# A change to a kernel

A Trainium2 kernel in raw Bass. Each change is traced through the code before it is run; then its result is given, and at the end why.

## The inputs

From the reference program:

~~~python
D_MODEL = 1024
BATCH = 1
SEQ = 1024
DEPTH = 1
DEC_BATCH = 8
DEC_SEQ = 1
PAST_LEN = 4096
PAGE_SIZE = 128
SWA_CONFIGS = ((128, 1), (512, 4), (2048, 16))
N_SWA_GROUPS = 3
SWA_HEADS = 8
SWA_HEAD_DIM = 64
SWA_WIDTH = N_SWA_GROUPS * SWA_HEADS * SWA_HEAD_DIM
SWA_OUT = SWA_HEADS * SWA_HEAD_DIM
SWA_BLOCK = 128
DN_HEADS = 8
DN_DK = 128
DN_DV = 128
DN_CONV = 4
DN_CONV_DIM = DN_HEADS * (2 * DN_DK + DN_DV)
DN_CHUNK = 64
N_EXPERT_GROUPS = 4
EXPERTS_PER_GROUP = 8
N_EXPERTS = N_EXPERT_GROUPS * EXPERTS_PER_GROUP
TOP_K_IN_GROUP = 2
D_EXPERT = 512
MOE_BLOCK = 128
EPS = 1e-6
IN_SIZES = (SWA_WIDTH, SWA_WIDTH, SWA_WIDTH, DN_CONV_DIM, DN_HEADS, DN_HEADS, DN_HEADS * DN_DV, D_MODEL, D_MODEL)
IN_WIDTH = 3 * SWA_WIDTH + DN_CONV_DIM + 2 * DN_HEADS + DN_HEADS * DN_DV + 2 * D_MODEL
kernel_name = "dilated_swa_gdn_hmoe_step"
~~~

The reference program's inputs, by name, type and shape:

~~~text
x_prompt: float32 [1, 1024, 1024]
x_sample: float32 [8, 1, 1024]
cache_swa0_kv: float32 [1, 8, 128, 2, 8, 64]
cache_swa1_kv: float32 [1, 8, 512, 2, 8, 64]
cache_swa2_kv: float32 [1, 8, 2048, 2, 8, 64]
state_dn_conv: float32 [1, 8, 3, 3072]
state_dn_S: float32 [1, 8, 8, 128, 128]
ln1_g: float32 [1, 1024]
w_in: float32 [1, 1024, 10768]
q_norm_g: float32 [1, 3, 64]
k_norm_g: float32 [1, 3, 64]
dn_conv_w: float32 [1, 4, 3072]
dn_a_log: float32 [1, 8]
dn_dt_bias: float32 [1, 8]
dn_norm_g: float32 [1, 128]
w_out_a: float32 [1, 512, 1024]
w_out_b: float32 [1, 1024, 1024]
w_o: float32 [1, 1024, 1024]
ln2_g: float32 [1, 1024]
w_rg: float32 [1, 1024, 4]
b_rg: float32 [1, 4]
w_re: float32 [1, 1024, 32]
b_re: float32 [1, 32]
w_e_gate: float32 [1, 32, 1024, 512]
w_e_up: float32 [1, 32, 1024, 512]
w_e_down: float32 [1, 32, 512, 1024]
~~~

## The kernel

This version passes the check below. Parts that the changes do not touch are left out, as marked.

~~~python
from contextlib import ExitStack
import concourse.bass as bass
from concourse import mybir
F32 = mybir.dt.float32
BF16 = mybir.dt.bfloat16
I32 = mybir.dt.int32
U32 = mybir.dt.uint32
ALU = mybir.AluOpType
ACT = mybir.ActivationFunctionType
AX = mybir.AxisListType
P = 128
D = 1024
KD = D // P
SEQ = 1024
NB = 8
TOK = SEQ + NB
NT = SEQ // P
EPS = 1e-6
# ... lines 19 to 21 left out
DNH, DK = 8, 128
# ... lines 23 to 30 left out
NE, NGE, EPG = 32, 4, 8
# ... lines 32 to 39 left out
class Chain:
    def __init__(self, eng, sem):
        self.eng, self.sem, self.n = eng, sem, 0
    def __call__(self, ins):
        self.n += 1
        ins.then_inc(self.sem, 1)
        self.eng.wait_ge(self.sem, self.n)
def bcast(ap, shape):
    return ap.to_broadcast(shape)
# ... lines 49 to 77 left out
    before = [j for j in range(n) if SLOTS[j] == SLOTS[n]]
# ... lines 79 to 87 left out
    elif kind in ("ga", "gb"):
# ... lines 89 to 106 left out
    step = Chain(pool, m.pool_step)
# ... lines 108 to 110 left out
    step(nc.gpsimd.affine_select(out=m.ident, in_=m.ident, compare_op=ALU.not_equal, fill=1.0, base=0,
                                 pattern=[[-1, P]], channel_multiplier=1))
# ... lines 113 to 115 left out
    step = Chain(dve, m.parity_ready)
# ... lines 117 to 125 left out
    step = Chain(pool, m.mask_step)
    step(nc.gpsimd.memset(m.mask_band, 0.0))
    yield
    step(nc.gpsimd.affine_select(out=m.triu, in_=m.ones, compare_op=ALU.is_ge, fill=0.0, base=0,
                                 pattern=[[1, P]], channel_multiplier=-1))
    yield
    step(nc.gpsimd.affine_select(out=m.mask_band[:, 0:P], in_=m.mask_band[:, 0:P],
                                 compare_op=ALU.is_ge, fill=NEG, base=0,
                                 pattern=[[1, P]], channel_multiplier=-1))
    yield
    step(nc.gpsimd.affine_select(out=m.mask_band[:, P:2 * P], in_=m.mask_band[:, P:2 * P],
                                 compare_op=ALU.is_ge, fill=NEG, base=0,
                                 pattern=[[-1, P]], channel_multiplier=1))
# ... lines 139 to 144 left out
    step(nc.gpsimd.affine_select(out=m.scratch_mask[:, 0:P], in_=m.scratch_mask[:, 0:P],
                                 compare_op=ALU.is_ge, fill=NEG, base=0,
                                 pattern=[[1, P]], channel_multiplier=-1))
# ... lines 148 to 152 left out
def stage_norm1(nc, m):
    tiles = [(t, P) for t in range(NT)] + [(NT, NB)]
    XB = 4
    with ExitStack() as ctx:
# ... lines 157 to 165 left out
        with nc.Block() as block:
# ... lines 167 to 192 left out
            def _(pool):
                build_constants(nc, m, pool)
                masks = build_masks(nc, m, pool)
                for t, n in tiles:
# ... lines 197 to 200 left out
                    nc.gpsimd.tensor_scalar(s[:, 1:2], s[:, 0:1], 1.0 / D, EPS, ALU.mult, ALU.add).then_inc(rstd_step, 1)
# ... lines 202 to 234 left out
def stage_attention(nc, m):
# ... lines 236 to 244 left out
    with ExitStack() as ctx:
        def sb(name, shape, dt=F32):
            return ctx.enter_context(nc.sbuf_tensor("at_" + name, shape, dt))[:]
# ... lines 248 to 273 left out
        S = semaphores(nc, m, "at", "q_projected k_projected v_projected q_squared k_squared q_summed k_summed "
                       "q_rstd k_rstd q_scaled k_scaled q_normed k_normed v_copied q_turned k_turned qT_ready "
                       "kT_ready scores_ready masked max_ready probs_ready probs_turned pT_ready heads_done o_ready "
                       "q_mean k_mean gain_landed")
# ... lines 278 to 299 left out
        with nc.Block() as block:
# ... lines 301 to 368 left out
            def _(pe):
# ... lines 370 to 435 left out
                def scores(a, hp):
                    g, t = prompt[a]
                    first = P * (not has_prev(g, t))
                    if 4 * a + hp >= 2:
                        pe.wait_ge(S["masked"], 4 * a + hp - 1)
                    for blk in range(first // P, 2):
                        for h in range(2):
                            own = slice(64 * h, 64 * h + 64)
# ... lines 444 to 473 left out
                def turn_k(n):
                    a = number[jobs[n]]
                    pe.wait_ge(S["k_normed"], n + 1)
                    if a >= 1:
                        pe.wait_ge(S["masked"], 4 * a)
# ... lines 479 to 524 left out
            def _(dve):
                def mask_and_max(a, hp):
# ... lines 527 to 532 left out
                    first = P * (not has_prev(g, t))
                    mask = m.mask_pair if g == 2 else m.mask_band[:, first:2 * P]
                    nc.vector.tensor_tensor(prob[:, hp % 2, :, first:2 * P], sps[:, hp % 2, :, first:2 * P],
                                            bcast(mask.unsqueeze(1), [P, 2, 2 * P - first]), ALU.add
                                            ).then_inc(S["masked"], 1)
                    dve.wait_ge(S["masked"], 4 * a + hp + 1)
                    nc.vector.tensor_reduce(orow[:, a % 2, HW + 2 * hp:HW + 2 * hp + 2], prob[:, hp % 2, :, first:2 * P],
                                            AX.X, ALU.max, negate=True).then_inc(S["max_ready"], 1)
                def copy_pT(a, hp):
                    g, t = prompt[a]
                    first = P * (not has_prev(g, t))
# ... lines 544 to 589 left out
                def sample_cols(g):
                    dve.wait_ge(R["exp_done"], g + 1)
                    for w, col in enumerate((d_top[:, 0:1], d_top[:, 1:2], d_prob[:, P:P + 1])):
                        ins = nc.vector.tensor_scalar(d_cols[:, w, :], of_h, col, None, ALU.mult)
                    ins.then_inc(R["cols_ready"], 1)
# ... lines 595 to 625 left out
                def square_sum(n, which):
# ... lines 627 to 630 left out
                    nc.vector.tensor_reduce(stat[banded(t, w), w, 0, :],
                                            sq[banded(t, w), w, :].rearrange("p (h e) -> p h e", h=NH),
                                            AX.X, ALU.add).then_inc(S[which + "_summed"], 1)
# ... lines 634 to 678 left out
            def _(act):
# ... lines 680 to 694 left out
                def exps(a, hp):
                    g, t = prompt[a]
                    first = P * (not has_prev(g, t))
# ... lines 698 to 705 left out
                for att, nxt in steps:
# ... lines 707 to 727 left out
                    if att:
                        act.wait_ge(S["heads_done"], 4 * a + 4)
                        nc.scalar.activation(orow[:, a % 2, 0:HW], po[:, :], ACT.Copy).then_inc(S["o_ready"], 1)
            @block.gpsimd
            def _(pool):
                for n, (g, t) in enumerate(jobs):
                    r = rows(t)
                    for which in "kq":
                        w = "qk".index(which)
                        own = stat[banded(t, w), w]
# ... lines 738 to 743 left out
                        nc.gpsimd.tensor_tensor(own[:, 2, :], own[:, 1, :], m.minus_half[banded(t, w), 0:NH],
# ... lines 745 to 756 left out
def stage_deltanet(nc, m):
    G3, C3 = 3, TOK // 3
    NC = NT
    with ExitStack() as ctx:
        def sb(name, shape, dt=F32):
            return ctx.enter_context(nc.sbuf_tensor("dn_" + name, shape, dt))[:]
        work, at = m.ring[:, 0:3, :].rearrange("p a b -> p (a b)"), [0]
        def carve(n):
            at[0] += n
            return work[:, at[0] - n:at[0]]
        cm = carve(2 * 4 * TOK).rearrange("p (a w t) -> p a w t", a=2, w=4)
        raw = carve(TOK + 3)
# ... lines 769 to 784 stand in the diff
        qs = sb("qs", [P, P])
        st_o = sb("st_o", [P, 3, NC])
        gate = sb("gate", [P, 6, NT + 1, DNH])
        beta, egc, neg_egc, kd, gcp, neg_gc, egt = (sb(x, [P, NC, DNH]) for x in
                                                    ("beta", "egc", "neg_egc", "kd", "gcp", "neg_gc", "egt"))
        bankp = [ctx.enter_context(nc.psum_tensor(f"dn_p{i}", [P, 512], F32))[:] for i in range(3)]
        x = [ctx.enter_context(nc.psum_tensor(f"dn_x{i}", [P, 4, P], F32))[:] for i in range(5)]
        baT = sqs[:, 0:2 * P + NB]
# ... lines 793 to 806 stand in the diff
        S_stored = [semaphore(nc, m, f"dn_S_stored{i}") for i in range(2)]
        for h in range(DNH):
            m.last_use[m.plan.index(("dn", h))] = (S["projected"], 12 * (h + 1))
# ... lines 810 to 812 left out
        def half(t, u):
            return t[:, 4 * u:4 * u + 4]
        def items_upto(slot):
            return -(-ITEMS * (slot + 1) // 24)
        with nc.Block() as block:
            @block.sync
            def _(sp):
# ... lines 820 to 824 left out
                for h in range(DNH):
# ... lines 826 to 833 left out
                    if h >= 1:
                        sp.wait_ge(S["S_ready"], NC * h)
                        sp.dma_start(m.p_S[h - 1], S_[:, (h - 1) % 2, :]).then_inc(S_stored[(h - 1) % 2], 16)
                sp.wait_ge(S["S_ready"], NC * DNH)
# ... lines 838 to 841 left out
            def _(pe):
# ... lines 843 to 851 left out
                def turn_ba():
                    pe.wait_ge(S["ba_kept"], 4)
                    for i in range(2):
                        nc.tensor.transpose(x[1][:, i, :], baT[:, i * P:(i + 1) * P], m.ident)
                    nc.tensor.transpose(x[1][0:NB, 2, 0:16], baT[0:16, 2 * P:2 * P + NB], m.ident[0:16, 0:16]
                                        ).then_inc(S["ba_turned"], 1)
                def turn_conv():
                    pe.wait_ge(S["rows_landed"], 32)
                    for cw in range(24):
                        mm = nc.tensor.transpose(conv_ps[cw // 16][:, cw % 16, 0:28], conv_rows[:, cw * P:(cw + 1) * P],
                                                 m.ident[0:28, 0:28])
                    mm.then_inc(S["conv_turned"], 1)
                def gate_sums():
# ... lines 865 to 867 left out
                    nc.tensor.matmul(x[2][:, 0, 0:64], m.ones, g, start=True, stop=True).then_inc(S["gc_done"], 1)
                beginnings = {0: turn_ba, 3: turn_conv, 6: gate_sums}
                def own(t, c):
                    return t[:, c * P:(c + 1) * P]
                def project(h, part, j, weights):
                    i = W_ORDER.index(part)
                    if i == 0 and j == 2 and h >= 2:
# ... lines 875 to 882 stand in the diff
                        mm = nc.tensor.matmul(bankp[j][:, 0:C3], weights[:, k, WPOS[part], :],
                                              m.hT[:, k, j * C3:(j + 1) * C3], start=(k == 0), stop=(k == KD - 1))
                        if k == KD - 1:
# ... lines 886 to 896 stand in the diff
                def key_products(h, u):
                    k = cm[:, h % 2, 1]
                    pe.wait_ge(S["silu_done"], 3 * h + 1)
                    if u:
                        pe.wait_ge(S["U_ready"], 2 * h + 1)
                    elif h:
                        pe.wait_ge(S["Tt_updated"], 12 * h)
                        pe.wait_ge(S["M_copied"], 12 * h)
                    else:
                        pe.wait_ge(S["gates_ready"], 1)
                    for c in range(4):
                        mm = nc.tensor.matmul(x[2][:, c, :], own(k, 4 * u + c), own(k, 4 * u + c), start=True, stop=True)
# ... lines 909 to 917 left out
                        mm.then_inc(S["R_done"], 1)
                        yield
# ... lines 920 to 926 stand in the diff
                    weights = chunk(pe, m, "dn", h).rearrange("p (k w n) -> p k w n", k=KD, w=4)
                    for part in ("k", "q"):
# ... lines 929 to 946 left out
                def turn_keys_values(h, i):
                    src, u = cm[:, h % 2, 1 if i < 2 else 2], i % 2
                    if i >= 2:
                        pe.wait_ge(S["silu_done"], 3 * h + 3)
                        pe.wait_ge(S["aT_ready"], 2 * h + u + 1)
                    elif h:
                        pe.wait_ge(S["S_ready"], NC * h)
                    for c in range(4):
                        mm = nc.tensor.transpose(side_bank[u][:, c, :], own(src, 4 * u + c), m.ident)
                    mm.then_inc(S["kv_turned"], 1)
                def query_products(h, u):
                    q, k = (cm[:, h % 2, w] for w in range(2))
                    pe.wait_ge(S["kv_ready"], 4 * h + u + 1)
                    for c in range(4):
                        mm = nc.tensor.matmul(side_bank[u][:, c, :], own(k, 4 * u + c), own(q, 4 * u + c),
                                              start=True, stop=True)
                    mm.then_inc(S["QK_done"], 1)
                def turn_o(h, u):
                    pe.wait_ge(S["o_scaled"], h + 1)
                    if h + 1 < DNH:
                        pe.wait_ge(S["kv_ready"], 4 * (h + 1) + u + 3)
                    for c in range(4):
# ... lines 969 to 1001 stand in the diff
                        elif lev < 3:
                            query_products(h, lev - 1)
                        elif lev == 3:
                            turn_keys_values(h, 2)
                            turn_keys_values(h, 3)
# ... lines 1007 to 1012 stand in the diff
                    state = S_[:, h % 2, :]
                    if point == 0:
                        if c:
                            pe.wait_ge(S["S_ready"], n)
                        else:
# ... lines 1018 to 1021 left out
                            pe.wait_ge(S["aT_ready"], 2 * (h + 1))
                        nc.tensor.matmul(ks_ps, k, state, start=True, stop=True).then_inc(S["ks_done"], 1)
                        if n:
                            pe.wait_ge(S["o_added"], n)
                        if c == 0:
                            pe.wait_ge(S["Tt_updated"], 12 * (h + 1))
# ... lines 1028 to 1034 stand in the diff
                        pe.wait_ge(S["qs_scaled"], n + 1)
                        nc.tensor.matmul(o2_ps, aT[:, c, :], vn, start=True, stop=True).then_inc(S["o2_done"], 1)
                for h in range(-1, DNH):
# ... lines 1038 to 1040 left out
                    for c in range(NC):
# ... lines 1042 to 1054 left out
            def _(act):
# ... lines 1056 to 1068 left out
                def evacuate(h, part, j):
# ... lines 1070 to 1072 left out
                    if part == "z":
                        ins = nc.scalar.activation(cm[:, h % 2, 3, j * C3:(j + 1) * C3], bank, ACT.Silu)
                    else:
# ... lines 1076 to 1080 left out
                        ins = nc.scalar.activation(raw[:, 3 + j * C3:3 + (j + 1) * C3], bank, ACT.Copy)
                    ins.then_inc(S["evac_act"], 1)
# ... lines 1083 to 1086 left out
                def square(h, part):
# ... lines 1088 to 1091 left out
                    elif h:
                        act.wait_ge(S["TMt_done"], 12 * h)
                    nc.scalar.activation(sqs, cm[:, h % 2, WPOS[part], :], ACT.Square).then_inc(S["squared"], 1)
                def exponentiate(h, u):
                    act.wait_ge(S["gates_ready"], 1)
                    act.wait_ge(S["R_done"], 2 * h + u + 1)
                    if h:
                        act.wait_ge(S["aT_ready"], 2 * h)
                    for c in range(4 * u, 4 * u + 4):
                        nc.scalar.activation(decay[:, c, :], x[u][:, c % 4, :], ACT.Exp,
# ... lines 1102 to 1109 stand in the diff
                            act.wait_ge(S["M_done"], 12 * h + 2 * lev + u + 1)
                            if lev:
# ... lines 1112 to 1124 stand in the diff
                def recur(h, c, point):
                    n = NC * h + c
                    if point == 0:
                        act.wait_ge(S["qs_done"], n + 1)
                        if n:
                            act.wait_ge(S["o_added"], n)
                        nc.scalar.activation(qs, qs_ps, ACT.Copy, scale=egc[:, c, h:h + 1]
                                             ).then_inc(S["qs_scaled"], 1)
                    elif point == 1:
                        act.wait_ge(S["v_done"], n + 1)
                        if n:
                            act.wait_ge(S["o2_done"], n)
                        nc.scalar.activation(vn, v_ps, ACT.Copy, scale=weight[:, h % 2, c:c + 1]
                                             ).then_inc(S["vn_copied"], 1)
                def beside(h, slot):
                    if slot in (2, 4, 6):
                        evacuate(h, "k", slot // 2 - 1)
                    elif slot == 10:
# ... lines 1143 to 1146 left out
                    elif slot == 12:
# ... lines 1148 to 1180 left out
            def _(dve):
# ... lines 1182 to 1210 left out
                for a, n in ((0, 16), (1, 8)):
                    c = slice(16 * a, 16 * a + n)
# ... lines 1213 to 1221 left out
                step(nc.vector.tensor_tensor(kd, gt, gcp, ALU.subtract))
                nc.vector.tensor_copy(beta, m.beta_all[:, 0:NT]).then_inc(S["gates_stepped"], 1)
                dve.wait_ge(S["act_gates"], 8)
# ... lines 1225 to 1230 stand in the diff
                    n = 3 * h + i
                    if tap == 1:
                        dve.wait_ge(S["tap0"], n + 1)
                    else:
                        dve.wait_ge(S["tapped"], 2 * n + tap - 1)
                    ins = nc.vector.scalar_tensor_tensor(out=conv[:, 0:SEQ], in0=raw[:, tap:tap + SEQ],
                                                         scalar=m.conv_w[:, cw, tap:tap + 1], in1=conv[:, 0:SEQ],
                                                         op0=ALU.mult, op1=ALU.add)
                    if tap < 3:
                        ins.then_inc(S["tapped"], 1)
# ... lines 1241 to 1243 left out
                    for j in range(3):
                        ins = nc.vector.scalar_tensor_tensor(out=new, in0=m.conv_state[:, cw, :, j],
                                                             scalar=m.conv_w[:, cw, j:j + 1], in1=new,
                                                             op0=ALU.mult, op1=ALU.add)
                        if j < 2:
                            step(ins)
# ... lines 1250 to 1263 stand in the diff
                                            ).then_inc(S["weight_ready"], 1)
# ... lines 1265 to 1271 stand in the diff
                        ins = nc.vector.scalar_tensor_tensor(out=U_[:, c, :], in0=x[2][:, c - 4 * u, :],
                                                             scalar=weight[:, h % 2, c:c + 1], in1=decay[:, c, :],
# ... lines 1274 to 1283 stand in the diff
                            20: ("v", 1), 21: ("v", 2), 22: ("v", 3)}
                    if slot == 12:
                        keep_sums(h, 0)
                    elif slot == 19:
                        keep_sums(h, 1)
                    elif slot in taps:
# ... lines 1290 to 1292 left out
                    elif slot in (15, 18):
                        first_Tt(h, slot // 18)
                def keep_keys_values(h, i):
                    u = i % 2
                    dve.wait_ge(S["kv_turned"], 4 * h + i + 1)
                    if i < 2:
                        ins = nc.vector.tensor_tensor(half(Kdec, u), side_bank[u],
                                                      half(bcast(kd[:, :, h:h + 1], [P, NC, P]), u), ALU.mult)
                    else:
                        dve.wait_ge(S["root_ready"], h + 1)
                        ins = nc.vector.tensor_tensor(half(Vt, u), side_bank[u],
                                                      half(bcast(root_nk.unsqueeze(2), [P, NC, P]), u), ALU.mult)
                    ins.then_inc(S["kv_ready"], 1)
                def keep_queries(h, u):
                    dve.wait_ge(S["QK_done"], 2 * h + u + 1)
                    nc.vector.tensor_tensor(half(aT, u), side_bank[u], half(decay, u), ALU.mult
                                            ).then_inc(S["aT_ready"], 1)
# ... lines 1310 to 1315 left out
                def sum_o(h):
                    dve.wait_ge(S["o_squared"], h + 1)
                    nc.vector.tensor_reduce(st_o[:, 0, :], o_sq, AX.X, ALU.add).then_inc(S["o_summed"], 1)
                def scale_o(h):
                    dve.wait_ge(S["o_rstd"], h + 1)
                    nc.vector.tensor_tensor(o_all, o_all, bcast(st_o[:, 2, :].unsqueeze(2), [P, NC, P]), ALU.mult
                                            ).then_inc(S["o_scaled"], 1)
                def levels(h):
# ... lines 1324 to 1331 stand in the diff
                            if h:
# ... lines 1333 to 1343 stand in the diff
                            keep_o(h - 1, 1)
                def recur(h, c, point):
                    n = NC * h + c
                    state = S_[:, h % 2, :]
                    if point == 0:
                        dve.wait_ge(S["ks_done"], n + 1)
                        nc.vector.scalar_tensor_tensor(out=X, in0=ks_ps, scalar=neg_egc[:, c, h:h + 1],
                                                       in1=Vt[:, c, :], op0=ALU.mult, op1=ALU.add
                                                       ).then_inc(S["X_ready"], 1)
                    elif point == 2:
# ... lines 1354 to 1357 left out
                        dve.wait_ge(S["o2_done"], n + 1)
                        dve.wait_ge(S["qs_scaled"], n + 1)
                        nc.vector.tensor_tensor(o_all[:, c, :], o2_ps, qs, ALU.add).then_inc(S["o_added"], 1)
                for h in range(-1, DNH):
# ... lines 1362 to 1366 left out
                    for c in range(NC):
# ... lines 1368 to 1374 left out
                    else:
                        sum_o(h)
                        scale_o(h)
                        dve.wait_ge(S["evac_act"], 12 * (h + 1))
# ... lines 1379 to 1381 left out
            def _(pool):
                step = Chain(pool, S["pool_step"])
                def tap0(h, part):
# ... lines 1385 to 1387 left out
                    pool.wait_ge(S["evac_act"], 12 * h + 3 * i + 3)
# ... lines 1389 to 1395 left out
                def root(h):
                    pool.wait_ge(S["ssq_kept"], 2 * h + 1)
# ... lines 1398 to 1419 stand in the diff
                    step(nc.gpsimd.tensor_tensor(st_o[:, 1, :], st_o[:, 1, :], nq[:, h % 2], ALU.add))
                    nc.gpsimd.tensor_tensor(st_o[:, 2, :], st_o[:, 1, :], m.minus_half[:, 0:NC], ALU.pow
                                            ).then_inc(S["o_rstd"], 1)
                for h in range(-1, DNH):
                    if h + 1 < DNH:
                        g = h + 1
# ... lines 1426 to 1445 stand in the diff
def stage_decode_deltanet(nc, m):
    HB = DNH * NB
    with ExitStack() as ctx:
        def sb(name, shape, dt=F32):
            return ctx.enter_context(nc.sbuf_tensor("dd_" + name, shape, dt))[:]
        def ps(name, shape):
            return ctx.enter_context(nc.psum_tensor("dd_" + name, shape, F32))[:]
        state = [m.ring[:, j, :].rearrange("p (b h v) -> p b h v", b=4, h=DNH) for j in SLOTS_S]
# ... lines 1454 to 1459 left out
        outer = sb("outer", [P, 2, 4, DK])
# ... lines 1461 to 1463 left out
        spread = ps("spread", [P, 2, 4, DK])
        tails = ps("tails", [P, 4, 512])[0:11]
        S = semaphores(nc, m, "dd", "diag_ready gates_spread eg_ready step qk_spread multiplied vnew_ready v_spread "
                       "outer_ready S_ready squares_summed mean_ready rstd_ready tails_turned tails_copied")
        q, k, v, z = (m.dn_s[:, w] for w in range(4))
        pairs = [(b, h) for b in range(NB) for h in range(DNH)]
        with nc.Block() as block:
# ... lines 1471 to 1517 left out
            def _(dve):
# ... lines 1519 to 1546 left out
                nc.vector.tensor_scalar(junk, at(5), 1.0 / DK, EPS, ALU.mult, ALU.add).then_inc(S["mean_ready"], 1)
# ... lines 1548 to 1584 left out
def stage_mix(nc, m):
    with ExitStack() as ctx:
        def sb(name, shape, dt=F32):
            return ctx.enter_context(nc.sbuf_tensor("mx_" + name, shape, dt))[:]
# ... lines 1589 to 1596 left out
        ya_ps = ctx.enter_context(nc.psum_tensor("mx_ya", [P, 512], F32))[:]
        oA_ps = ctx.enter_context(nc.psum_tensor("mx_oA", [P, 4, P], F32))[:]
        S = semaphores(nc, m, "mx", "ln_done lse_ready exp_done merge_step oA_ready oA_turned oAT_ready "
                       "product_done gate_ready ya_done part_done gated mix_ready zeros_ready y_cleared")
# ... lines 1601 to 1619 left out
        with nc.Block() as block:
# ... lines 1621 to 1700 left out
            def _(act):
# ... lines 1702 to 1707 left out
                def keep_oA(t):
# ... lines 1709 to 1713 left out
                    nc.scalar.activation(oAT[:, j % 2, :, at:at + r], oA_ps[:, :, 0:r], ACT.Copy).then_inc(S["oAT_ready"], 1)
# ... lines 1715 to 1732 left out
            def _(dve):
# ... lines 1734 to 1762 left out
                def mix(n):
# ... lines 1764 to 1772 left out
                    for dst, a, b in outs:
                        ins = nc.vector.tensor_tensor(dst, ya_ps[:, a:b], gates[:, 1, a:b], ALU.mult)
                    ins.then_inc(S["gated"], 1)
                    dve.wait_ge(S["part_done"], n + 1)
                    dve.wait_ge(S["gated"], n + 1)
                    for dst, a, b in outs:
                        ins = nc.vector.tensor_tensor(dst, dst, part[:, n % 2, a:b], ALU.add)
                    ins.then_inc(S["mix_ready"], 1)
# ... lines 1781 to 1791 left out
def stage_residual(nc, m):
    with ExitStack() as ctx:
        def sb(name, shape, dt=F32):
            return ctx.enter_context(nc.sbuf_tensor("rs_" + name, shape, dt))[:]
# ... lines 1796 to 1802 left out
        S = semaphores(nc, m, "rs", "x1_done x1_ready squared mean_ready rstd_ready h_ready h_turned hT_ready "
                       "logits_done logits_ready zeroed")
# ... lines 1805 to 1929 left out
CE = mybir.EngineType
def load_expert(sp, m, w, e, p):
    src = (m.w_e_gate, m.w_e_up, m.w_e_down)[w][bass.ds(e, 1)].rearrange("a (p k) n -> (a p) (k n)", p=P)
    sp.dma_start(m.ring[:, 3 * p + w, :], src).then_inc(m.expert_landed[w][p], 16)
def stage_route(nc, m):
    T = NT + 1
    with ExitStack() as ctx:
        def sb(name, shape, dt=F32):
            return ctx.enter_context(nc.sbuf_tensor("rt_" + name, shape, dt))[:]
# ... lines 1939 to 1955 left out
        both = sb("both", [P, T, NE])
        e2, s2, pg = (sb(x, [P, T]) for x in ("e2", "s2", "pg"))
        before = sb("before", [P, T + 1, NE])
        over = sb("over", [P, NE, 9, 2])
        blocks = sb("blocks", [P, 2, NE])
        sums = [sb(f"sums{i}", [P, 2, 16 + NE]) for i in range(2)]
        ends = sums[1][:, :, 16:16 + NE]
        first = sb("first", [P, 2, NE])
# ... lines 1964 to 1983 left out
        S = semaphores(nc, m, "rt", "iotas step exp_done shifted second_ready pool_step consts hots_ready ranked "
                       "begun_ready owners_counted owners_ready one_hots_ready tokens_placed")
        lg = m.logits[:, :, 0:4]
        le_all = m.logits[:, :, 4:36].rearrange("p t (g e) -> p t g e", g=NGE)
        with nc.Block() as block:
            @block.sync
            def _(sp):
                sp.wait_ge(S["owners_ready"], 1)
                first = nc.values_load(m.block_expert[0:1, 0:1], engines=(CE.SP,), min_val=0, max_val=NE - 1)
# ... lines 1993 to 2024 left out
            def _(dve):
# ... lines 2026 to 2050 left out
                nc.vector.tensor_tensor(e2, top[:, 2], top[:, 1], ALU.subtract).then_inc(S["second_ready"], 1)
# ... lines 2052 to 2143 left out
def stage_experts(nc, m):
    rows_of = (P, LIGHT)
    with ExitStack() as ctx:
        def sb(name, shape, dt=F32):
            return ctx.enter_context(nc.sbuf_tensor("ex_" + name, shape, dt))[:]
# ... lines 2149 to 2160 left out
        S = semaphores(nc, m, "ex", "column_ready fetch_next all_stored padded")
# ... lines 2162 to 2395 left out
def build(nc, a, out):
# ... lines 2397 to 2427 left out
    with ctx:
        def sb(name, shape, dt=F32):
            return ctx.enter_context(nc.sbuf_tensor(name, shape, dt))[:]
        m.hT = sb("hT", [P, KD, TOK])
        m.ring = sb("ring", [P, RING, SLOT])
        m.ident, m.ones, m.triu = (sb(x, [P, P]) for x in ("ident", "ones", "triu"))
# ... lines 2434 to 2445 left out
        m.norm_s = sb("norm_s", [NB, 2, DNH])
# ... lines 2447 to 2512 left out
~~~

## The check

Each version is built for the chip and then run in the instruction-level simulator with its race detector on. The run must end, and the outputs must be finite and agree with the reference within bounds. A version can fail by a data race, a semaphore race, a deadlock, NaN or inf, wrong values, a read of memory that it has not written, or a refusal by the build. The simulator fills memory that was never written with NaN and refuses most reads of bytes that still belong to an earlier tile. The race detector takes semaphore waits and drains, with what follows from them, as order. Queue order serves between TensorE's matmuls and transposes, except in the row-tile case below; on another engine it does not order a compute instruction's write after an earlier compute instruction's read, whatever the distance. It also counts as data races, when nothing orders them, two engines on one PSUM bank and 32-partition quadrant, reads included; two matmuls from different row tiles of one tiling mode into one bank and quadrant; and two Pool instructions in which different Q7 cores both read or both write the same 16 partitions, the cores being counted from each operand's start partition. A wait on an engine's compute instruction covers its earlier compute instructions. Most reads of SBUF or PSUM bytes last written under another tensor's name are refused, padding included.

## Change 1, to the kernel above

~~~diff
--- before.py
+++ after.py
@@ -769,16 +769,23 @@
         conv = carve(TOK)
         decay = carve(1024).rearrange("p (c k) -> p c k", c=NC)
         spare = m.ring[:, 5, :].rearrange("p (a c k) -> p a c k", a=4, c=NC)
-        aT, U_, Us, T = (spare[:, i] for i in range(4))
-        Tts = [sb(f"Tt{i}", [P, NC, P]) for i in range(2)]
+        aT, U_ = (spare[:, i] for i in range(2))
+        Us = [m.ring[:, 5, 2048 + 512 * i:2560 + 512 * i].rearrange("p (c k) -> p c k", c=NC) for i in range(2)]
+        T, Ttb = (m.ring[:, 5, 3072 + 512 * i:3584 + 512 * i].rearrange("p (c k) -> p c k", c=NC) for i in range(2))
+        Tt = sb("Tt", [P, NC, P])
+        Uc = sb("Uc", [P, NC, 64])
+        is_hi = sb("is_hi", [P, 1])
+        lo, hi = slice(0, 64), slice(64, P)
+        QUADS = (lo, hi)
         Vt, Kdec, o_all = (sb(n, [P, NC, P]) for n in ("Vt", "Kdec", "o_all"))
         sqs = sb("sqs", [P, TOK])
-        M = sqs[:, 0:NC * P].rearrange("p (c k) -> p c k", c=NC)
+        M = sqs[:, 0:NC * 64].rearrange("p (c k) -> p c k", c=NC)
         o_sq = conv[:, 0:NC * P].rearrange("p (c k) -> p c k", c=NC)
         nk, inv_nk, root_nk = (sb(n, [P, NC]) for n in ("nk", "inv_nk", "root_nk"))
         nq, weight = (sb(n, [P, 2, NC]) for n in ("nq", "weight"))
         plus_half = sb("plus_half", [P, NC])
-        level = sb("level", [P, 7, P])
+        level = sb("level", [P, 6, P])
+        blocks = sb("blocks", [P, 7, 64])
         S_ = sb("S", [P, 2, P])
         X = sb("X", [P, P])
         vn = sb("vn", [P, P])
@@ -793,14 +800,16 @@
         conv_rows = m.oBT.rearrange("p h t -> p (h t)")[0:28, 0:24 * P]
         conv_ps = [x[i].rearrange("p c k -> p (c k)").rearrange("p (w r) -> p w r", w=16) for i in (3, 4)]
         side_bank = [x[4], bankp[2].rearrange("p (c k) -> p c k", c=4)]
-        turn_bank = [b.rearrange("p (c k) -> p c k", c=4) for b in bankp[0:2]]
+        xq = [b.rearrange("p c k -> p (c k)")[:, 0:256].rearrange("p (c k) -> p c k", c=4) for b in x[0:4]]
+        TM_ps = [b[:, 0:256].rearrange("p (c k) -> p c k", c=4) for b in bankp[0:2]]
         ks_ps, v_ps, ds_ps = (x[4][:, i, :] for i in range(3))
         qs_ps, o2_ps = (x[3][:, i, :] for i in range(2))
+        ssq_ps = [bankp[1][:, 0:NT + 1], x[2][:, 0, 0:NT + 1]]
         S = semaphores(nc, m, "dn", "ba_done gates_stepped dve_step g_ready gc_done act_gates gates_ready projected "
                        "evac_act ssq_done ssq_kept weight_ready root_ready tap0 conv_done silu_done squared "
                        "R_done decay_ready KK_done U_ready QK_done kv_turned kv_ready "
-                       "aT_ready turned_T Tt_ready T_ready Us_ready M_done M_copied TMt_done "
-                       "Tt_updated ks_done qs_done X_ready qs_scaled v_done vn_copied o2_done "
+                       "aT_ready turned_T Tt_ready T_ready Us_ready M_done M_copied TMt_done blocks_ready "
+                       "Uc_ready T_updated Tt_updated ks_done qs_done X_ready qs_scaled v_done vn_copied o2_done "
                        "ds_done S_ready o_added o_squared o_summed o_rstd o_scaled o_turned oT_ready "
                        "tails_kept pool_step raw_zero tapped S_zero ba_zero ba_kept ba_turned rows_landed conv_turned "
                        "conv_ready")
@@ -875,8 +884,8 @@
                         pe.wait_ge(S["oT_ready"], 2 * (h - 1))
                     elif i == 0 and j == 2 and h == 1:
                         pe.wait_ge(S["kv_ready"], 4)
-                    if j == 0 and i >= 2:
-                        pe.wait_ge(S["ssq_kept"], 2 * h + i - 1)
+                    if i == 2 and j == 1:
+                        pe.wait_ge(S["ssq_kept"], 2 * h + 1)
                     elif i:
                         pe.wait_ge(S["evac_act"], 12 * h + 3 * (i - 1) + j + 1)
                     for k in range(KD):
@@ -886,11 +895,14 @@
                             mm.then_inc(S["projected"], 1)
                         yield
                 def square_sums(h, w):
-                    pe.wait_ge(S["evac_act"], 12 * h + (7 if w else 4))
+                    if w:
+                        pe.wait_ge(S["U_ready"], 2 * h + 2)
+                    else:
+                        pe.wait_ge(S["evac_act"], 12 * h + 5)
                     pe.wait_ge(S["squared"], 2 * h + w + 1)
                     for t in range(NT + 1):
                         n = P if t < NT else NB
-                        mm = nc.tensor.matmul(bankp[0][0:n, t:t + 1], sqs[:, t * P:t * P + n], m.ones[:, 0:1],
+                        mm = nc.tensor.matmul(ssq_ps[w][0:n, t:t + 1], sqs[:, t * P:t * P + n], m.ones[:, 0:1],
                                               start=True, stop=True)
                     mm.then_inc(S["ssq_done"], 1)
                     yield
@@ -920,7 +932,9 @@
                 def turn_first(h, u):
                     pe.wait_ge(S["Tt_ready"], 2 * h + u + 1)
                     for c in range(4):
-                        mm = nc.tensor.transpose(x[u][:, c, :], Tts[h % 2][:, 4 * u + c, :], m.ident)
+                        for q in QUADS:
+                            mm = nc.tensor.matmul(xq[u][q, c, :], Ttb[q, 4 * u + c, :], blocks[q, 6, :],
+                                                  start=True, stop=True)
                     mm.then_inc(S["turned_T"], 1)
                     yield
                 def head(h):
@@ -969,33 +983,36 @@
                         mm = nc.tensor.transpose(side_bank[u][:, c, :], o_all[:, 4 * u + c, :], m.ident)
                     mm.then_inc(S["o_turned"], 1)
                 def levels(h):
-                    Tt = Tts[h % 2]
-                    if h:
-                        pe.wait_ge(S["o_added"], NC * h)
-                    pe.wait_ge(S["evac_act"], 12 * (h + 1))
-                    for lev in range(6):
+                    for lev in range(5):
+                        pe.wait_ge(S["Us_ready"], 5 * h + lev + 1)
                         for u in range(2):
-                            pe.wait_ge(S["Us_ready"], 12 * h + 2 * lev + u + 1)
-                            pe.wait_ge(S["T_ready"], 12 * h + 2 * lev + u + 1)
+                            if lev:
+                                pe.wait_ge(S["T_updated"], 10 * h + 2 * (lev - 1) + u + 1)
+                            else:
+                                pe.wait_ge(S["T_ready"], 2 * h + u + 1)
                             for c in range(4):
-                                mm = nc.tensor.matmul(x[u][:, c, :], Us[:, 4 * u + c, :], T[:, 4 * u + c, :],
-                                                      start=True, stop=True)
+                                for q in QUADS:
+                                    mm = nc.tensor.matmul(xq[u][q, c, :], Us[lev % 2][q, 4 * u + c, :],
+                                                          T[q, 4 * u + c, :], start=True, stop=True)
                             mm.then_inc(S["M_done"], 1)
+                        if lev == 0:
+                            pe.wait_ge(S["ssq_kept"], 2 * h + 2)
+                            if h:
+                                pe.wait_ge(S["o_added"], NC * h)
+                            pe.wait_ge(S["evac_act"], 12 * (h + 1))
                         for u in range(2):
                             pe.wait_ge(S["M_copied"], 12 * h + 2 * lev + u + 1)
                             if lev:
                                 pe.wait_ge(S["Tt_updated"], 12 * h + 2 * (lev - 1) + u + 1)
                             for c in range(4):
-                                mm = nc.tensor.matmul(x[2 + u][:, c, :], M[:, 4 * u + c, :], Tt[:, 4 * u + c, :],
-                                                      start=True, stop=True)
+                                for q in QUADS:
+                                    nc.tensor.matmul(TM_ps[u][q, c, :], Ttb[q, 4 * u + c, :], M[q, 4 * u + c, :],
+                                                     start=True, stop=True)
+                            for c in range(4):
+                                for q in QUADS:
+                                    mm = nc.tensor.matmul(xq[2 + u][q, c, :], M[q, 4 * u + c, :], Ttb[q, 4 * u + c, :],
+                                                          start=True, stop=True)
                             mm.then_inc(S["TMt_done"], 1)
-                        if lev == 5:
-                            return
-                        for u in range(2):
-                            pe.wait_ge(S["Tt_updated"], 12 * h + 2 * lev + u + 1)
-                            for c in range(4):
-                                mm = nc.tensor.transpose(turn_bank[u][:, c, :], Tt[:, 4 * u + c, :], m.ident)
-                            mm.then_inc(S["turned_T"], 1)
                         if lev == 0:
                             turn_keys_values(h, 0)
                             turn_keys_values(h, 1)
@@ -1007,6 +1024,19 @@
                         elif h:
                             turn_o(h - 1, 0)
                             turn_o(h - 1, 1)
+                    for u in range(2):
+                        pe.wait_ge(S["T_updated"], 10 * h + 8 + u + 1)
+                        for c in range(4):
+                            mm = nc.tensor.matmul(xq[u][hi, c, :], U_[lo, 4 * u + c, hi], T[lo, 4 * u + c, :],
+                                                  start=True, stop=True)
+                        mm.then_inc(S["M_done"], 1)
+                    for u in range(2):
+                        pe.wait_ge(S["M_copied"], 12 * h + 10 + u + 1)
+                        pe.wait_ge(S["Tt_updated"], 12 * h + 8 + u + 1)
+                        for c in range(4):
+                            mm = nc.tensor.matmul(xq[2 + u][lo, c, :], M[hi, 4 * u + c, :],
+                                                  Tt[hi, 4 * u + c, hi], start=True, stop=True)
+                        mm.then_inc(S["TMt_done"], 1)
                 def recur(h, c, point):
                     q, k = (cm[:, h % 2, w, c * P:(c + 1) * P] for w in range(2))
                     n = NC * h + c
@@ -1028,7 +1058,7 @@
                         nc.tensor.matmul(qs_ps, q, state, start=True, stop=True).then_inc(S["qs_done"], 1)
                     elif point == 1:
                         pe.wait_ge(S["X_ready"], n + 1)
-                        nc.tensor.matmul(v_ps, Tts[h % 2][:, c, :], X, start=True, stop=True).then_inc(S["v_done"], 1)
+                        nc.tensor.matmul(v_ps, Tt[:, c, :], X, start=True, stop=True).then_inc(S["v_done"], 1)
                     else:
                         pe.wait_ge(S["vn_copied"], n + 1)
                         nc.tensor.matmul(ds_ps, Kdec[:, c, :], vn, start=True, stop=True).then_inc(S["ds_done"], 1)
@@ -1102,8 +1132,8 @@
                                              bias=neg_gc[:, c, h:h + 1]).then_inc(S["decay_ready"], 1)
                 def first_T(h):
                     for u in range(2):
-                        act.wait_ge(S["turned_T"], 12 * h + u + 1)
-                        nc.scalar.activation(half(T, u), x[u], ACT.Copy).then_inc(S["T_ready"], 1)
+                        act.wait_ge(S["turned_T"], 2 * h + u + 1)
+                        nc.scalar.activation(half(T, u), xq[u], ACT.Copy).then_inc(S["T_ready"], 1)
                 def levels(h):
                     for lev in range(6):
                         for u in range(2):
@@ -1112,13 +1142,10 @@
                                 act.wait_ge(S["TMt_done"], 12 * h + 2 * (lev - 1) + u + 1)
                             else:
                                 act.wait_ge(S["ssq_done"], 2 * (h + 1))
-                            nc.scalar.activation(half(M, u), x[u], ACT.Copy).then_inc(S["M_copied"], 1)
+                            own = slice(0, P) if lev < 5 else hi
+                            nc.scalar.activation(half(M, u)[own], xq[u][own], ACT.Copy).then_inc(S["M_copied"], 1)
                         if lev == 0 and h:
                             square_o(h - 1)
-                        if lev < 5:
-                            for u in range(2):
-                                act.wait_ge(S["turned_T"], 12 * h + 2 * (lev + 1) + u + 1)
-                                nc.scalar.activation(half(T, u), turn_bank[u], ACT.Copy).then_inc(S["T_ready"], 1)
                 def square_o(h):
                     act.wait_ge(S["o_added"], NC * (h + 1))
                     nc.scalar.activation(o_sq, o_all, ACT.Square).then_inc(S["o_squared"], 1)
@@ -1225,6 +1252,7 @@
                 dve.wait_ge(S["gates_stepped"], 2)
                 nc.vector.tensor_scalar(neg_egc, egc, -1.0, None, ALU.mult).then_inc(S["gates_ready"], 1)
                 dve.wait_ge(S["gates_ready"], 1)
+                dve.wait_ge(S["blocks_ready"], 2)
                 def conv_taps(h, part, tap):
                     i = W_ORDER.index(part)
                     cw = 8 * WPOS[part] + h
@@ -1250,14 +1278,14 @@
                     ins.then_inc(S["conv_done"], 1)
                 def keep_sums(h, w):
                     dve.wait_ge(S["ssq_done"], 2 * h + w + 1)
-                    nc.vector.tensor_scalar(m.norm_s[:, w, h:h + 1], bankp[0][0:NB, NT:NT + 1], EPS, None, ALU.add)
+                    nc.vector.tensor_scalar(m.norm_s[:, w, h:h + 1], ssq_ps[w][0:NB, NT:NT + 1], EPS, None, ALU.add)
                     if w:
-                        nc.vector.tensor_scalar(nq[:, h % 2], bankp[0][:, 0:NT], EPS, EPS * DK, ALU.add, ALU.mult
+                        nc.vector.tensor_scalar(nq[:, h % 2], ssq_ps[w][:, 0:NT], EPS, EPS * DK, ALU.add, ALU.mult
                                                 ).then_inc(S["ssq_kept"], 1)
                         return
                     if h:
                         dve.wait_ge(S["root_ready"], h)
-                    nc.vector.tensor_scalar(nk, bankp[0][:, 0:NT], EPS, None, ALU.add).then_inc(S["ssq_kept"], 1)
+                    nc.vector.tensor_scalar(nk, ssq_ps[w][:, 0:NT], EPS, None, ALU.add).then_inc(S["ssq_kept"], 1)
                     dve.wait_ge(S["ssq_kept"], 2 * h + 1)
                     step(nc.vector.reciprocal(inv_nk, nk))
                     nc.vector.tensor_tensor(weight[:, h % 2], beta[:, :, h], inv_nk, ALU.mult
@@ -1265,7 +1293,7 @@
                     dve.wait_ge(S["weight_ready"], h + 1)
                 def lower(h, u):
                     if h:
-                        dve.wait_ge(S["Us_ready"], 12 * h)
+                        dve.wait_ge(S["M_done"], 12 * h)
                     dve.wait_ge(S["KK_done"], 2 * h + u + 1)
                     dve.wait_ge(S["decay_ready"], 8 * h + 4 * (u + 1))
                     for c in range(4 * u, 4 * u + 4):
@@ -1274,10 +1302,15 @@
                                                              op0=ALU.mult, op1=ALU.mult)
                     ins.then_inc(S["U_ready"], 1)
                 def first_Tt(h, u):
-                    Tt = half(Tts[h % 2], u)
+                    first = half(Ttb, u)
                     dve.wait_ge(S["U_ready"], 2 * h + u + 1)
-                    step(nc.vector.tensor_tensor(Tt, half(U_, u), bcast(level[:, 0, :].unsqueeze(1), [P, 4, P]), ALU.mult))
-                    nc.vector.tensor_tensor(Tt, bcast(m.ident.unsqueeze(1), [P, 4, P]), Tt, ALU.subtract
+                    nc.vector.scalar_tensor_tensor(out=half(Uc, u), in0=half(U_, u)[:, :, hi], scalar=is_hi[:, 0:1],
+                                                   in1=half(U_, u)[:, :, lo], op0=ALU.mult, op1=ALU.add
+                                                   ).then_inc(S["Uc_ready"], 1)
+                    dve.wait_ge(S["Uc_ready"], 2 * h + u + 1)
+                    step(nc.vector.tensor_tensor(first, half(Uc, u), bcast(blocks[:, 0, :].unsqueeze(1), [P, 4, 64]),
+                                                 ALU.mult))
+                    nc.vector.tensor_tensor(first, bcast(blocks[:, 6, :].unsqueeze(1), [P, 4, 64]), first, ALU.subtract
                                             ).then_inc(S["Tt_ready"], 1)
                 def beside(h, slot):
                     taps = {7: ("k", 1), 8: ("k", 2), 9: ("k", 3), 13: ("q", 1), 14: ("q", 2), 15: ("q", 3),
@@ -1324,8 +1357,21 @@
                     for lev in range(6):
                         for u in range(2):
                             dve.wait_ge(S["TMt_done"], 12 * h + 2 * lev + u + 1)
-                            nc.vector.tensor_tensor(half(Tts[h % 2], u), half(Tts[h % 2], u), x[2 + u], ALU.subtract
-                                                    ).then_inc(S["Tt_updated"], 1)
+                            full = half(Tt, u)
+                            if lev < 4:
+                                nc.vector.tensor_tensor(half(T, u), half(T, u), TM_ps[u], ALU.subtract
+                                                        ).then_inc(S["T_updated"], 1)
+                                nc.vector.tensor_tensor(half(Ttb, u), half(Ttb, u), xq[2 + u], ALU.subtract
+                                                        ).then_inc(S["Tt_updated"], 1)
+                            elif lev == 4:
+                                nc.vector.tensor_tensor(half(T, u)[lo], half(T, u)[lo], TM_ps[u][lo], ALU.subtract
+                                                        ).then_inc(S["T_updated"], 1)
+                                for q in QUADS:
+                                    ins = nc.vector.tensor_tensor(full[q, :, q], half(Ttb, u)[q], xq[2 + u][q], ALU.subtract)
+                                ins.then_inc(S["Tt_updated"], 1)
+                            else:
+                                nc.vector.tensor_scalar(full[lo, :, hi], xq[2 + u][lo], -1.0, None, ALU.mult
+                                                        ).then_inc(S["Tt_updated"], 1)
                         if lev == 0:
                             keep_keys_values(h, 0)
                             keep_keys_values(h, 1)
@@ -1333,11 +1379,11 @@
                                 sum_o(h - 1)
                         elif lev < 3:
                             keep_queries(h, lev - 1)
-                            if lev == 2 and h:
-                                scale_o(h - 1)
                         elif lev == 3:
                             keep_keys_values(h, 2)
                             keep_keys_values(h, 3)
+                            if h:
+                                scale_o(h - 1)
                         elif lev == 4 and h:
                             dve.wait_ge(S["evac_act"], 12 * h)
                             keep_o(h - 1, 0)
@@ -1398,22 +1444,31 @@
                     if h:
                         pool.wait_ge(S["kv_ready"], 4 * h)
                     nc.gpsimd.tensor_tensor(root_nk, nk, plus_half, ALU.pow).then_inc(S["root_ready"], 1)
-                def masked(h, lev, u):
-                    n = 12 * h + 2 * lev + u
+                def masked(h, lev):
                     if lev == 0:
-                        pool.wait_ge(S["U_ready"], 2 * h + u + 1)
-                    if n >= 2:
-                        pool.wait_ge(S["M_done"], n - 1)
-                    nc.gpsimd.tensor_tensor(half(Us, u), half(U_, u), bcast(level[:, 1 + lev, :].unsqueeze(1), [P, 4, P]),
+                        pool.wait_ge(S["Uc_ready"], 2 * h + 2)
+                    if lev >= 2:
+                        pool.wait_ge(S["M_done"], 12 * h + 2 * (lev - 2) + 2)
+                    elif h:
+                        pool.wait_ge(S["M_done"], 12 * (h - 1) + (10 if lev == 0 else 8))
+                    nc.gpsimd.tensor_tensor(Us[lev % 2], Uc, bcast(blocks[:, 1 + lev, :].unsqueeze(1), [P, NC, 64]),
                                             ALU.mult).then_inc(S["Us_ready"], 1)
+                step(nc.gpsimd.memset(Tt, 0.0))
+                step(nc.gpsimd.memset(is_hi, 0.0))
+                step(nc.gpsimd.memset(is_hi[hi], 1.0))
                 step(nc.gpsimd.memset(level, 0.0))
-                for lev, s in enumerate((1, 2, 4, 8, 16, 32, 64)):
+                for lev, s in enumerate((1, 2, 4, 8, 16, 32)):
                     view = level[:, lev, :].rearrange("p (b x r) -> p b x r", x=2, r=s)[:, :, 1, :]
                     step(nc.gpsimd.memset(view, 1.0))
                     step(nc.gpsimd.affine_select(out=view, in_=view, compare_op=ALU.is_ge, fill=0.0, base=0,
                                                  pattern=[[-2 * s, P // (2 * s)], [0, s]], channel_multiplier=1))
                     step(nc.gpsimd.affine_select(out=view, in_=view, compare_op=ALU.is_ge, fill=0.0, base=s - 1,
                                                  pattern=[[2 * s, P // (2 * s)], [0, s]], channel_multiplier=-1))
+                nc.gpsimd.tensor_tensor(blocks[:, 0:6, :], level[:, :, lo], level[:, :, hi], ALU.add
+                                        ).then_inc(S["blocks_ready"], 1)
+                nc.gpsimd.tensor_tensor(blocks[:, 6, :], m.ident[:, lo], m.ident[:, hi], ALU.add
+                                        ).then_inc(S["blocks_ready"], 1)
+                pool.wait_ge(S["blocks_ready"], 2)
                 def rstd_o(h):
                     pool.wait_ge(S["o_summed"], h + 1)
                     step(nc.gpsimd.tensor_scalar(st_o[:, 1, :], st_o[:, 0, :], 1.0 / DK, None, ALU.mult))
@@ -1426,20 +1481,18 @@
                         tap0(g, "k")
                         tap0(g, "q")
                         root(g)
-                        masked(g, 0, 0)
-                        masked(g, 0, 1)
+                        masked(g, 0)
+                        masked(g, 1)
                         tap0(g, "v")
                         pool.wait_ge(S["silu_done"], 3 * g + 3)
                         pool.wait_ge(S["evac_act"], 12 * g + 12)
                         step(nc.gpsimd.tensor_copy(m.dn_s[:, :, g, :], cm[:, g % 2, :, SEQ:TOK]))
-                        masked(g, 1, 0)
-                        masked(g, 1, 1)
+                        masked(g, 2)
                     if h >= 0:
                         rstd_o(h)
                     if h + 1 < DNH:
-                        for lev in range(2, 6):
-                            for u in range(2):
-                                masked(h + 1, lev, u)
+                        for lev in range(3, 5):
+                            masked(h + 1, lev)
                 norms = m.norm_s.rearrange("p w h -> p (w h)")
                 pool.wait_ge(S["ssq_kept"], 2 * DNH)
                 step(nc.gpsimd.tensor_tensor(norms, norms, m.minus_half[0:NB, 0:2 * DNH], ALU.pow))
~~~

### Trace

1. The hunks in order.
 - Buffers: slot 5 of `m.ring` now holds `aT`, `U_`, two `Us`, `T` and `Ttb`. `Tts` becomes one `Tt`. New are `Uc`, `is_hi` and `blocks`. `M` is 64 wide, and `level` has 6 rows.
 - PSUM: `xq` lies in x[0..3], `TM_ps` in bankp[0..1], and `ssq_ps` in bankp[1] and x[2]. New semaphores are `blocks_ready`, `Uc_ready` and `T_updated`.
 - PE: `project`, `square_sums`, `turn_first`, `levels` and `recur` change.
 - ACT: `first_T` and `levels` change, with the T copies removed.
 - DVE: there is a `blocks_ready` wait, and `keep_sums`, `lower`, `first_Tt` and `levels` change; `scale_o` moves from level 2 to level 3.
 - Pool: `masked` does both halves at once, new constants are built, and the schedule changes.

2. Space and slots. Bytes per partition: `Tts` 8192 goes; `Tt` 4096, `Uc` 2048 and `blocks` 1792 come; `level` loses 512; `is_hi` is a few bytes. The sum is smaller. In slot 5 the element ranges are U_ 1024–2047, Us 2048–2559 and 2560–3071, T 3072–3583, Ttb 3584–4095: disjoint.

3. Constants. For s=2 the two selects keep p in [4b, 4b+2) for columns in the odd half of block b. For s up to 32 each block lies inside one 64×64 diagonal block, so `level[:, :, lo] + level[:, :, hi]` folds it without overlap. `blocks[:, 6]` is the folded identity. The `is_hi[hi]` memset starts at partition 64, so its cores differ from the full memset's; `step` puts a completion wait between the two. DVE waits `blocks_ready` 2, which also covers the earlier memset of `Tt`. PE reads `blocks[:, 6]` only behind `Tt_ready`, which DVE raises after that wait.

4. Is `Uc` right on partitions 64–127? It is U hi plus U lo there. The lo columns have row above column. `keep_queries` forms `aT` from QK and `decay` alone, so `decay` must already be zero there, and `lower` multiplies by `decay`. The extra term is zero.

5. Algebra. M = Us^T T, `TM_ps` = Ttb^T M = T M, and `xq[2+u]` = M^T Ttb is its transpose; both copies subtract the matching product. Levels 0–4 use `blocks[:, 1..5]`, that is s = 2 to 32. The last step has M21 = U[lo,hi]^T T11 in rows hi, then M21^T times Tt[hi,hi], negated into Tt[lo,hi]. That is the inverse's off-diagonal block. Tt[hi,lo] stays zero from the memset. Shapes are 64×64 per chunk throughout.

6. Semaphore counts, head h. M_done, TMt_done, M_copied and Tt_updated are 10+2=12 each; T_updated is 8+2=10; Us_ready 5; turned_T, T_ready and Uc_ready 2. For h=1, level 0 waits Us_ready 6, T_ready 3 and 4; level 3 waits T_updated 15 and 16; the last step waits T_updated 19, 20 and Tt_updated 21, 22. All match the producers.

7. Row tiles: do two of them meet in one bank and quadrant? In levels 0–4, row tile lo writes quadrants 0–1 and hi writes 2–3. The last step goes from row tile lo into x[u] hi, which level 4 wrote from row tile hi. Between them stand M_copied, TMt_done and `T_updated, 10 * h + 8 + u + 1`. The write into xq[2+u] lo from row tile hi follows Tt_updated of level 4. The next head's `turn_first` sits behind `Tt_ready`, and `lower` waited M_done 12h. All are ordered by completion.

8. Bank conflicts with ACT and DVE. x[u] at level 2 is rewritten after T_updated of level 1, which follows TMt_done and hence M_copied. `TM_ps` is rewritten after Tt_updated, raised on DVE after the T subtraction that read it. At level 0 the o_added, evac_act and ssq_kept waits stand before the first write of bankp and x[2..3]; the M products ahead of them use only x[0..1]. The next head's first projection into bankp[0] or [1] has no printed wait of its own for j=0,1, but the PE queue already waited T_updated 10h+10.

9. Moved sums. `square_sums(h,0)` waits evac_act 12h+5, the evacuation of q's j=1, so bankp[1] is free; project i=2, j=1 waits ssq_kept 2h+1. The replaced j=0 wait is now evac_act 12h+4, right for bankp[0]. `square_sums(h,1)` waits U_ready 2h+2, so DVE has finished KK in x[2]; level 0 waits ssq_kept 2h+2 before writing x[2]. Could these waits precede their producers on PE? The order inside `head` is left out. DVE runs `first_Tt(h,1)` at slot 18, before `keep_sums(h,1)` at 19, so U_ready 2h+2 does not depend on the second sum on DVE. The PE side cannot be settled from printed lines.

10. Reuse of SBUF.
 - Us[0] at level 0 waits M_done 12(h-1)+10, its level 4 reader; Us[1] waits +8, its level 3 reader; level 3 waits M_done of level 1.
 - Uc is rewritten after `lower` waited M_done 12h; the level 4 product waited Us_ready 5h, so Pool's last read is covered. The same wait covers U_.
 - T: ACT's copy waits turned_T, behind the same chain.
 - `Tt` is now single: is level 4 of h+1 ordered after v products of head h? DVE waited o2_done for every chunk in `recur`. Closed.
 - M over `sqs`: level 0 waits ssq_done; the next `square` waits TMt_done 12h. The level 5 copy waits TMt_done of level 4.

11. Same-engine reads on DVE. `first_Tt` waits Uc_ready, and the masked product goes through `step`. T and Ttb are reread at level+1 after a TMt_done that depends on the previous T_updated and Tt_updated. Per the Trainium skill's Vector engine page, a semaphore is what makes such a read safe, and each has one.

12. Operands. Each DVE level op has one PSUM input, and its SBUF and PSUM sides share a start of 0 or 64. Pool touches only SBUF. Matmul operands share row start 0 or 64, and outputs start at 0 or 64, the tile starts that the skill's TensorE page allows.

13. Deadlock on Pool. `masked(g,2)` needs level 0's M_done, for which Us 0 and 1 are already made. `rstd_o` needs `sum_o` after DVE level 0. Levels 3 and 4 of `masked` come next, each needing the M products of levels 1 and 2. `scale_o` at DVE level 3 precedes `turn_o` at PE level 4. No cycle appears.

14. Weighing. No fault survives. The riskiest access is the second square sum in x[2], closed by `pe.wait_ge(S["U_ready"], 2 * h + 2)` and the ssq_kept wait in level 0; what remains is its unseen place in `head`. The forecast is a pass.

Verdict before the run: it passes the check (chance of passing: 80 in 100).

### Result

The version passed the check. It also gave the right result on a Trainium2 chip.

## Why change 1 passed

A near version failed with a data race:

~~~text
PsumBankConflict: PSUM bank conflict (core 0): DVE READ(dn_x3) and the earlier PE WRITE(dn_x3) both use PSUM bank 6, partitions 0-31, and nothing orders them: the earlier instruction is PE instruction #2369 and engine DVE is only synchronized with PE instructions through #2359.
Prior Instruction I-6073 :  PE Matmult out=[dt.float32@dn_x3_set+389:[[512, 128], [1, 1]]] in=[dt.float32@ones_set:[[128, 128], [1, 1]], dt.float32@dn_sqs_set+640:[[1032, 128], [1, 128]]] start_tensor_calc=True stop_tensor_calc=True tile_size=(128, 128) tile_position=(0, 0) 
[cut]
~~~

From that version to this one:

~~~diff
--- before.py
+++ after.py
@@ -805,5 +805,5 @@
         ks_ps, v_ps, ds_ps = (x[4][:, i, :] for i in range(3))
         qs_ps, o2_ps = (x[3][:, i, :] for i in range(2))
-        ssq_ps = [x[3][:, 3, 16 * w:16 * w + NT + 1] for w in range(2)]
+        ssq_ps = [bankp[1][:, 0:NT + 1], x[2][:, 0, 0:NT + 1]]
         S = semaphores(nc, m, "dn", "ba_done gates_stepped dve_step g_ready gc_done act_gates gates_ready projected "
                        "evac_act ssq_done ssq_kept weight_ready root_ready tap0 conv_done silu_done squared "
@@ -885,5 +885,7 @@
                     elif i == 0 and j == 2 and h == 1:
                         pe.wait_ge(S["kv_ready"], 4)
-                    if i:
+                    if i == 2 and j == 1:
+                        pe.wait_ge(S["ssq_kept"], 2 * h + 1)
+                    elif i:
                         pe.wait_ge(S["evac_act"], 12 * h + 3 * (i - 1) + j + 1)
                     for k in range(KD):
@@ -894,6 +896,8 @@
                         yield
                 def square_sums(h, w):
-                    if h:
-                        pe.wait_ge(S["ssq_kept"], 2 * h + w - 1)
+                    if w:
+                        pe.wait_ge(S["U_ready"], 2 * h + 2)
+                    else:
+                        pe.wait_ge(S["evac_act"], 12 * h + 5)
                     pe.wait_ge(S["squared"], 2 * h + w + 1)
                     for t in range(NT + 1):
@@ -993,4 +997,5 @@
                             mm.then_inc(S["M_done"], 1)
                         if lev == 0:
+                            pe.wait_ge(S["ssq_kept"], 2 * h + 2)
                             if h:
                                 pe.wait_ge(S["o_added"], NC * h)
~~~

The squares' sums share PSUM with other live work, so their placement needs an order against that work. In the near version both sums sat in x[3], the bank of `qs_ps` and `o2_ps`, and `square_sums` waited only on `ssq_kept`, for h above 0, and on `squared`.

The message's PE write is at column 389 = 3·128 + 5, with `sqs` offset 640 = 5·128. That is w = 0, t = 5. DVE read the same bank while synchronized only through PE instruction #2359, not #2369. The reader is likely the `o2_ps` addition of the previous head's recurrence; the message does not name its statement. The rule is the checker's: two engines on one bank and quadrant need an order, whatever the columns. The PSUM page states the same hazard for the chip.

Here the first sum uses bankp[1] behind `pe.wait_ge(S["evac_act"], 12 * h + 5)`, when ACT has emptied q's j = 1, and the next projection there waits `ssq_kept` 2h+1. The second uses x[2], which the recurrence does not use, behind `U_ready` 2h+2, after DVE's last `lower` read. Level 0 then waits `ssq_kept` 2h+2 before reusing either bank.

The trace in hindsight. The forecast was right. Step 9 decided it, with step 8 for the earlier readers of bankp. Recounted: evac_act 12h+5 is q's j = 1, evac_act 12h+4 guards bankp[0], and T_updated 10h+10 is the last half of level 4.

Step 9 left the order inside `head` open; those lines are left out, and the pass shows that in the simulator and the chip run the waits were met. Step 4's zero in `decay` also rested on left-out lines; the correct values support it. The trace did not spell out that x[3] and x[4] serve the recurrence while x[2] does not, which, with the waits, is why the second sum's new place is safe.

To carry over. When small results move into a PSUM bank that interleaved work may use, list every engine's reads and writes of that whole bank and quadrant, not only of the chosen columns. Then check a wait before the first write and another before the bank's next use.
